# A change to a kernel

A Trainium2 kernel in raw Bass. Each change is traced through the code before it is run; then its result is given, and at the end why.

## The inputs

From the reference program:

~~~python
D_MODEL = 1024
BATCH = 1
SEQ = 128
DEPTH = 2
DEC_BATCH = 1
DEC_SEQ = 128
PAST_LEN = 128
GRID_W = 64
N_EVEN = (DEPTH + 1) // 2
N_ODD = DEPTH // 2
MLA_HEADS = 8
QK_NOPE = 64
QK_ROPE = 32
QK_HEAD = QK_NOPE + QK_ROPE
V_HEAD = 64
Q_LORA = 256
KV_LORA = 128
ROPE_THETA = 10000.0
MLA_WIDTH = MLA_HEADS * V_HEAD
SC_GROUPS = 8
SC_WIDTH = D_MODEL // 2
SC_KERNEL = 3
IN0_WIDTH = Q_LORA + KV_LORA + QK_ROPE + 3 * SC_WIDTH
IN0_SPLITS = (Q_LORA, Q_LORA + KV_LORA, Q_LORA + KV_LORA + QK_ROPE,
              Q_LORA + KV_LORA + QK_ROPE + SC_WIDTH, Q_LORA + KV_LORA + QK_ROPE + 2 * SC_WIDTH)
CONF_KERNEL = 31
D_FF = 2816
N_EXPERTS = 8
TOP_K = 2
D_FF_EXPERT = 3584
Q_BLOCK = 128
EPS = 1e-6
kernel_name = "hybrid_mla_shortconv_conformer_moe_dit_step"
~~~

The reference program's inputs, by name, type and shape:

~~~text
x_prompt: float32 [1, 128, 1024]
x_sample: float32 [1, 128, 1024]
cache_ckv: float32 [1, 1, 128, 128]
cache_kpe: float32 [1, 1, 128, 32]
c: float32 [1, 1024]
c_ctx: float32 [1024]
ada_w: float32 [2, 1024, 6144]
ada_b: float32 [2, 6144]
norm_mix: float32 [2, 1024]
norm_ffn: float32 [2, 1024]
w_in: float32 [1, 1024, 1952]
q_a_norm: float32 [1, 256]
w_qb: float32 [1, 256, 768]
kv_a_norm: float32 [1, 128]
w_kvb: float32 [1, 128, 1024]
q_norm: float32 [1, 96]
k_norm: float32 [1, 96]
w_sc: float32 [1, 3, 512]
w_o: float32 [1, 1024, 1024]
ffn_gu: float32 [1, 1024, 5632]
ffn_down: float32 [1, 2816, 1024]
conv_pw1: float32 [1, 1024, 2048]
conv_pw1_b: float32 [1, 2048]
conv_dw: float32 [1, 31, 1024]
conv_dw_b: float32 [1, 1024]
conv_ln_g: float32 [1, 1024]
conv_ln_b: float32 [1, 1024]
conv_pw2: float32 [1, 1024, 1024]
conv_pw2_b: float32 [1, 1024]
router: float32 [1, 1024, 8]
moe_gu: float32 [1, 8, 1024, 7168]
moe_down: float32 [1, 8, 3584, 1024]
~~~

## The kernel

This version passes the check below. Parts that the changes do not touch are left out, as marked.

~~~python
import concourse.bass as bass
from concourse import mybir
from contextlib import ExitStack
F32 = mybir.dt.float32
F32R = mybir.dt.float32r
I32 = mybir.dt.int32
ALU = mybir.AluOpType
ACT = mybir.ActivationFunctionType
AX = mybir.AxisListType.X
P = 128
D = 1024
KT = D // P
KH = KT // 2
TILES = 2
HEADS, NOPE, ROPE, VH = 8, 64, 32, 64
QK = NOPE + ROPE
# ... lines 17 to 21 left out
D_FF, D_FFE, EXPERTS = 2816, 3584, 8
UNIT = 256
UC = UNIT // P
# ... lines 25 to 27 left out
RAWS = 7
SPLITS = 6
DIAGS = 6
PIECE = 2048
# ... lines 32 to 49 left out
def ffn_stream(units):
    out = []
    for u in range(units):
        out += [("a", u), ("b", u)]
        if u >= 2:
            out.append(("d", u - 2))
    return out + [("d", units - 2), ("d", units - 1)]
def plan():
# ... lines 58 to 76 left out
    order.extend([("wo", h, kh) for h in (0, 1) for kh in (0, 1)])
    ada(ADA_GATE[1])
    order.extend([("ffn", k, u) for k, u in ffn_stream(D_FF // UNIT)])
    order.extend([("pw1", k, u) for u in range(4) for k in "ab"])
    ada(ADA_CONV)
    ada(ADA_GATE[2])
    order.extend([("pw2", h, kh) for h in (0, 1) for kh in (0, 1)])
    ada(ADA_GATE[3])
    return order
ORDER = plan()
STREAM = {p: n for n, p in enumerate(ORDER)}
DIRECT = [p for p in ORDER if p[0] == "ada"]
SPLIT = [p for p in ORDER if p[0] != "ada"]
NUM = {p: n for n, p in enumerate(SPLIT)}
# ... lines 91 to 104 stand in the diff
    with ctx:
        def sb(name, shape, dt=F32, where=None):
            return (where or ctx).enter_context(nc.sbuf_tensor(name, shape, dt))
        ring = ExitStack()
        raw = sb("raw", [P, RAWS, PIECE], where=ring)
        ring.close()
        low = sb("low", [P, RAWS, PIECE], F32R)
        high = sb("high", [P, SPLITS, PIECE], F32R)
        x = sb("x", [P, TILES, D])
# ... lines 114 to 116 left out
        gate = sb("gate", [P, TILES, D])
        ph = ExitStack()
        upH = sb("upH", [P, 2, UC, TILES * P], F32R, where=ph)
        upL = sb("upL", [P, 2, UC, TILES * P], F32R, where=ph)
        ph.close()
        ph = ExitStack()
        vTpad = sb("vTpad", [P, SCC, TILES, P + 2], where=ph)
        ph.close()
        sb("up_space", [P, 4 * UC * TILES * P])
# ... lines 126 to 135 left out
        ph = ExitStack()
        z0 = sb("z0", [P, TILES, Z0], where=ph)
        kv_lat = sb("kv_lat", [P, 3, KV_LORA], where=ph)
        kpe_c = sb("kpe_c", [P, ROPE], where=ph)
        kv_gain = sb("kv_gain", [P, KV_LORA], where=ph)
        q_gain = sb("q_gain", [P, QK], where=ph)
        k_gain = sb("k_gain", [P, QK], where=ph)
        vals = sb("vals", [P, 3, HEADS, VH], where=ph)
        qT = sb("qT", [QK, TILES, HEADS, P], where=ph)
        kT = sb("kT", [QK, 3, HEADS, P], where=ph)
        work = sb("work", [P, 3 * HEADS * P], where=ph)
        ph.close()
        ph = ExitStack()
        act = sb("act", [P, 2, TILES, UNIT], where=ph)
        ph.close()
        ph = ExitStack()
        ag = sb("ag", [P, 2, TILES, 512], where=ph)
        uT = sb("uT", [P, KT, TILES, P + 2 * PAD], where=ph)
        sg = sb("sg", [P, UC, TILES, P], where=ph)
        sq = sb("sq", [P, KT, TILES * P], where=ph)
        diag = sb("diag", [P, DIAGS, P], where=ph)
        stat = sb("stat", [P, 2, TILES * P], where=ph)
        pw2_b = sb("pw2_b", [1, D], where=ph)
        ph.close()
        ph = ExitStack()
        tokH = sb("tokH", [P, TILES, D], F32R, where=ph)
        tokL = sb("tokL", [P, TILES, D], F32R, where=ph)
        slotH = sb("slotH", [P, KT, P], F32R, where=ph)
# ... lines 164 to 170 stand in the diff
        route = sb("route", [P, EXPERTS, 4], where=ph)
        rt = sb("rt", [P, 16, TILES, EXPERTS], where=ph)
        ecol = sb("ecol", [P, 4], where=ph)
        gcol = sb("gcol", [P, 4], where=ph)
# ... lines 175 to 180 stand in the diff
        stage = hid[:, :, :].rearrange("p k n -> p (k n)").rearrange("p (w t n) -> p w t n", w=2, t=TILES)
        gbT = gate[:, :, :].rearrange("p t d -> p (t d)")[:, 0:SCC * TILES * P].rearrange(
            "p (c t n) -> p c t n", c=SCC, t=TILES)
        heads_raw = work[:, 0:2 * HEADS * QK].rearrange("p (s h d) -> p s h d", s=2, h=HEADS)
        heads_sq = work[:, 2 * HEADS * QK:3 * HEADS * QK].rearrange("p (h d) -> p h d", h=HEADS)
# ... lines 186 to 191 left out
        def S(name):
            if name not in sems:
                sems[name] = ctx.enter_context(nc.semaphore(name))
            return sems[name]
# ... lines 196 to 204 left out
        def cat(ap):
            return ap.rearrange("p a b -> p (a b)")
        def w_slot(ring, n, shape):
            size = 1
            for s in shape:
                size *= s
            v = ring[:, n, 0:size]
            if len(shape) == 2:
                return v.rearrange("p (a b) -> p a b", a=shape[0])
            if len(shape) == 3:
                return v.rearrange("p (a b c) -> p a b c", a=shape[0], b=shape[1])
            return v
        def low_slot(m):
            if m < N_SPLIT:
                return STREAM[SPLIT[m]] % RAWS
            return (m - N_SPLIT + N_DENSE) % RAWS
        def width(piece):
# ... lines 222 to 225 left out
            if piece[0] == "win" and piece[1] == 0:
                return KH * Z0
            return PIECE
        def gu_parts(w_gu, ff, u, kh):
# ... lines 230 to 233 left out
        def product(eng, *piece):
            eng.wait_ge(S("piece_used"), NUM[piece] + 1)
        block = ctx.enter_context(nc.Block())
        @block.sync
        def _(sp):
            def load(n, piece):
                slot, use = n % RAWS, n // RAWS
                arrived = S(f"raw_in{slot}")
                if n >= RAWS:
                    last = ORDER[n - RAWS]
                    if last in DNUM:
                        sp.wait_ge(S("direct_used"), DNUM[last] + 1)
                    else:
                        sp.wait_ge(S("piece_used"), NUM[last] + 1)
                kind = piece[0]
                if kind in ("ffn", "pw1") and piece[1] != "d":
                    w, ff = (t["ffn_gu"][0], D_FF) if kind == "ffn" else (t["conv_pw1"][0], D)
                    dst = w_slot(raw, slot, (KH, 2, UNIT))
                    g, u = gu_parts(w, ff, piece[2], "ab".index(piece[1]))
                    sp.dma_start(dst[:, :, 0, :], g).then_inc(arrived, 16)
                    sp.dma_start(dst[:, :, 1, :], u).then_inc(arrived, 16)
                    return 32
                if kind == "ffn":
                    dst = w_slot(raw, slot, (UC, D))
                    src = t["ffn_down"][0].rearrange("(u c p) n -> u p c n", p=P, c=UC)[piece[2]]
                elif kind == "ada":
                    (l, c), kh = piece[1], piece[2]
                    dst = w_slot(raw, slot, (KH, 512))
                    src = col_part(t["ada_w"][l], kh, c * 512, 512)
                elif kind == "win":
                    c0, cw = W_CHUNK[piece[1]]
                    dst = w_slot(raw, slot, (KH, cw))
                    src = col_part(t["w_in"][0], piece[2], c0, cw)
                elif kind == "qb":
                    dst = w_slot(raw, slot, (2, HEADS * QK))
                    src = t["w_qb"][0].rearrange("(k p) n -> p k n", p=P)
                elif kind == "kvb":
                    dst = w_slot(raw, slot, (1, D))
                    src = t["w_kvb"][0].rearrange("(k p) n -> p k n", p=P)
                else:
                    w = t["w_o"][0] if kind == "wo" else t["conv_pw2"][0]
                    dst = w_slot(raw, slot, (KH, 512))
                    src = col_part(w, piece[2], piece[1] * 512, 512)
                sp.dma_start(dst, src).then_inc(arrived, 16)
                return 16
            for n, piece in enumerate(ORDER):
                load(n, piece)
            def expert_load(e, first, i, free):
                kind, u = STREAM_E[i]
# ... lines 283 to 298 stand in the diff
                    last = ORDER[first + i - RAWS]
                    if last in DNUM:
                        sp.wait_ge(S("direct_used"), DNUM[last] + 1)
                    else:
                        sp.wait_ge(S("piece_used"), NUM[last] + 1)
                lead = RAWS if passes == 0 else 0
                for i in range(lead):
                    expert_load(0, first, i, lambda: dense_free(i))
                for i in range(lead, PER_E if lead else 0):
                    expert_load(0, first, i, lambda: sp.wait_ge(S("piece_used"), split + i - RAWS + 1))
                with sp.Fori(1 if lead else 0, EXPERTS) as e:
                    for i in range(PER_E):
                        expert_load(e, first, i,
                                    lambda: sp.wait_ge(S("piece_used"), e * PER_E + (split + i - RAWS + 1)))
            experts(0)
            sp.wait_ge(S("flag_ready"), 1)
            most = sp.value_load(flag[0:1, 0:1], min_val=0, max_val=TILES * P)
            with sp.If(most > 1):
                experts(1)
            sp.wait_ge(S("y_ready"), 1)
            sp.dma_start(outs[0][0], x[:, 0, :]).then_inc(S("y_out"), 16)
            sp.dma_start(outs[1][0], x[:, 1, :]).then_inc(S("y_out"), 16)
            sp.wait_ge(S("y_out"), 32)
        def loads_of(piece):
            return 2 if piece[0] in ("ffn", "pw1") and piece[1] != "d" else 1
        def arrived_value(n):
            return 16 * sum(loads_of(ORDER[m]) for m in range(n % RAWS, n + 1, RAWS))
        def slot_total(slot):
# ... lines 327 to 334 stand in the diff
        def _(pool):
            st = Steps(pool)
            st.do(pool.memset(small[:, 48:64], -0.5), "exponent")
            def inverse_root(c0, cw, need):
                pool.wait_ge(S("ms_ready"), need)
                st.mark(pool.tensor_tensor(small[:, c0:c0 + cw], small[:, c0:c0 + cw], small[:, 48:48 + cw],
                                           ALU.pow), "rstd_ready")
            def gate_bias(i):
                l, c0 = i // 2, (2 if i % 2 == 0 else 5) * D
                src = t["ada_b"][l:l + 1, c0:c0 + D].partition_broadcast(P)
# ... lines 345 to 348 left out
                for tt in range(TILES):
                    pool.dma_start(gate[:, tt, :], src).then_inc(S("gate_bias"), 16)
# ... lines 351 to 366 left out
        def _(a):
# ... lines 368 to 379 left out
            for name, src in rows.items():
                a.dma_start(prow[ROWS[name]:ROWS[name] + src.shape[0], 0, :], src).then_inc(S("rows_in"), 16)
            a.dma_start(prow[0:96, 1, :], t["ada_b"].rearrange("l (r f) -> (l r) f", f=P)).then_inc(S("rows_in"), 16)
            for half in range(2):
                src = t["conv_dw"][0].rearrange("j (r f) -> (j r) f", f=P)[half * 124:(half + 1) * 124, :]
                a.dma_start(prow[0:124, 2 + half, :], src).then_inc(S("rows_in"), 16)
# ... lines 386 to 394 left out
            def high_part(n, w=PIECE):
                m = STREAM[SPLIT[n]]
                a.wait_ge(S(f"raw_in{m % RAWS}"), arrived_value(m))
                if n >= SPLITS:
                    a.wait_ge(S("piece_used"), n - SPLITS + 1)
                a.activation(high[:, n % SPLITS, 0:w], raw[:, m % RAWS, 0:w], ACT.Copy).then_inc(S("high_ready"), 1)
# ... lines 401 to 457 left out
            def head_transposes_out(i):
                dst = qT[:, i] if i < 2 else kT[:, i - 2]
                for half in range(2):
                    a.wait_ge(S("heads_T"), 2 * i + half + 1)
                    st.mark(a.activation(cat(dst[:, half * 4:half * 4 + 4, :]), bank[0:QK, 7, :], ACT.Copy),
                            "heads_out")
            def values_out(i):
                b0 = (4, 0, 2)[i]
                a.wait_ge(S("heads_in"), 3 + i)
                src = cat(bank[:, b0:b0 + 2, :]).rearrange("p (h d) -> p h d", h=HEADS)[:, :, NOPE:]
# ... lines 468 to 524 left out
            for u in range(n_units):
# ... lines 526 to 534 left out
                for v in ([u - 1] if u >= 1 else []) + ([u] if u + 1 == n_units else []):
                    a.wait_ge(S("ffn_T"), v + 1)
                    if v >= 2:
                        a.wait_ge(S("piece_used"), NUM[("ffn", "d", v - 2)] + 1)
                    src = bank[:, 6, :].rearrange("p (t c n) -> p c t n", t=TILES, c=UC)
# ... lines 540 to 544 left out
            def glu_gate(u):
                a.wait_ge(S("pw1_T"), u + 1)
                if u:
                    a.wait_ge(S("glu_ready"), UC * u)
                for c in range(UC):
                    k = u * UC + c
                    src = bank[:, 4:6, (UC + c) * P:(UC + c + 1) * P]
# ... lines 552 to 562 left out
            for u in range(4):
# ... lines 564 to 568 left out
                for tt in range(TILES):
                    st.mark(a.activation(ag[:, u % 2, tt, :], bank[:, 2 * (u % 2) + tt, :], ACT.Copy), "ag_ready")
# ... lines 571 to 575 left out
            for k in range(DVE_TILES, KT):
                for j in range(TAPS):
# ... lines 578 to 580 left out
                    st.mark(a.activation(diag[:, i % DIAGS, :], ident, ACT.Copy,
# ... lines 582 to 593 left out
            for k in range(KT):
                st.mark(a.activation(hid[:, k, :], hid[:, k, :], ACT.Silu,
# ... lines 596 to 598 left out
            for tt in range(TILES):
                st.mark(a.activation(hidH[:, :, tt * P:(tt + 1) * P], hid4[:, :, tt, :], ACT.Copy), "hid_high")
            named("pw2", 1, 1)
            def first_expert(kind, u):
                i = NUM_E[(kind, u)]
                n, m = N_DENSE + i, N_SPLIT + i
# ... lines 605 to 615 stand in the diff
            a.wait_ge(S("top2_diff"), 1)
            st.mark(a.activation(small[:, 2:4], small[:, 0:2], ACT.Exp), "top2_exp")
            def experts(first, split, passes):
                ge = passes * EXPERTS
# ... lines 620 to 631 stand in the diff
                    n, m = first + i, split + i
                    value, per = expert_value(first, i)
                    a.wait_ge(S(f"raw_in{n % RAWS}"), e * per + value)
# ... lines 635 to 648 stand in the diff
                            part(e, *STREAM_E[i])
# ... lines 650 to 669 stand in the diff
                        a.activation(outH[:, h * 512:(h + 1) * 512], bank[:, 4 + h, :], ACT.Copy).then_inc(
                            S("out_high"), 1)
                    if not last:
                        parts(e, PER_E + LEAD - 1, PER_E + LEAD, last)
                        silu(e + 1, 0)
# ... lines 675 to 681 stand in the diff
                with a.Fori(0, EXPERTS - 1) as e:
                    body(e, False)
                body(EXPERTS - 1, True)
            experts(N_DENSE, N_SPLIT, 0)
            a.wait_ge(S("flag_ready"), 1)
            most = a.value_load(flag[0:1, 0:1], min_val=0, max_val=TILES * P)
            with a.If(most > 1):
                experts(N_DENSE + EXPERTS * PER_E, N_SPLIT + EXPERTS * PER_E, 1)
        @block.vector
        def _(v):
            st = Steps(v)
            def low_part(n, w=PIECE):
                v.wait_ge(S("high_ready"), n + 1)
                v.tensor_tensor(low[:, STREAM[SPLIT[n]] % RAWS, 0:w], raw[:, STREAM[SPLIT[n]] % RAWS, 0:w],
                                high[:, n % SPLITS, 0:w].bitcast(F32), ALU.subtract).then_inc(S("low_ready"), 1)
            def named(*piece):
                low_part(NUM[piece], width(piece))
            def mean_square(i):
                v.wait_ge(S("sum_sq"), 2 * i + 2)
                st.do(v.tensor_scalar(small[:, 0:2], small[:, 16:18], 1.0 / D, EPS, ALU.mult, ALU.add), "ms_ready")
# ... lines 702 to 719 left out
            def hidden_low(high_count):
                for tt in range(TILES):
                    v.wait_ge(S("hid_high"), high_count + tt + 1)
                    st.mark(v.tensor_tensor(hidL[:, :, tt * P:(tt + 1) * P], hid4[:, :, tt, :],
                                            hidH[:, :, tt * P:(tt + 1) * P].bitcast(F32), ALU.subtract), "hid_low")
# ... lines 725 to 732 left out
            def mod_out(chunk, b):
                l, c = chunk
                v.wait_ge(S("ada_summed"), ada_n[0])
                dst = mod[:, l, {0: 0, 1: 1, 3: 2, 4: 3}[c // 2], (c % 2) * 4:(c % 2) * 4 + 4, :]
# ... lines 737 to 739 left out
            def gate_out(chunk, b):
                c0 = (chunk[1] % 2) * 512
# ... lines 742 to 744 left out
                for tt in range(TILES):
                    dst = gate[:, tt, c0:c0 + 512]
# ... lines 747 to 809 left out
            def heads_in(i):
                dst = heads_raw[:, i % 2]
                if i >= 2:
                    v.wait_ge(S("heads_T"), 2 * (i - 1))
                if i < 2:
# ... lines 815 to 818 left out
                    src = bank[:, 2 * i:2 * i + 2, 0:4 * QK]
                    st.do(v.tensor_copy(dst.rearrange("p (a h) d -> p a (h d)", a=2), src), "heads_in")
                else:
# ... lines 822 to 827 left out
                    src = cat(bank[:, b0:b0 + 2, :]).rearrange("p (h d) -> p h d", h=HEADS)[:, :, 0:NOPE]
# ... lines 829 to 832 left out
            def heads_norm(i):
# ... lines 834 to 843 left out
                if rotate:
                    half = ROPE // 4
# ... lines 846 to 909 left out
            for c in range(SCC):
                for j in range(3):
                    w = par[:, ROWS["w_sc"] + j * SCC + c:ROWS["w_sc"] + j * SCC + c + 1]
                    src = vTpad[:, c, :, j:j + P]
                    dst = hid4[:, 4 + c, :, :]
# ... lines 915 to 953 left out
            for u in range(n_units):
# ... lines 955 to 967 left out
                for w in ([u - 1] if u >= 1 else []) + ([u] if u + 1 == n_units else []):
                    v.wait_ge(S("ffn_high"), w + 1)
                    src = bank[:, 6, :].rearrange("p (t c n) -> p c t n", t=TILES, c=UC)
# ... lines 971 to 987 left out
            def glu(u):
                v.wait_ge(S("sg_ready"), UC * (u + 1))
# ... lines 990 to 994 left out
                v.wait_ge(S("glu_ready"), UC * (u + 1))
            def conv_taps(ks, j0, j1):
                for j in range(j0, j1):
                    for k in ks:
                        dst = hid4[:, k, :, :]
                        src = uT[:, k, :, j:j + P]
# ... lines 1001 to 1039 left out
            st.do(v.tensor_scalar(stat[:, 0, :], bank[:, 0, 0:TILES * P], 1.0 / D, None, ALU.mult), "ln_part")
            st.do(v.tensor_tensor(hid[:, :, :], hid[:, :, :],
                                  stat[:, 0, :].unsqueeze(1).to_broadcast([P, KT, TILES * P]), ALU.subtract),
                  "centred")
            v.wait_ge(S("ln_sum"), 2)
            st.do(v.tensor_scalar(stat[:, 0, :], bank[:, 1, 0:TILES * P], 1.0 / D, EPS, ALU.mult, ALU.add), "ln_part")
# ... lines 1046 to 1050 left out
            v.wait_ge(S("ln_silu"), KT)
            hidden_low(10)
            named("pw2", 1, 1)
            def first_expert(kind, u):
                i = NUM_E[(kind, u)]
                n, m = N_DENSE + i, N_SPLIT + i
# ... lines 1057 to 1063 stand in the diff
            ada_rows_out(ADA_GATE[3][0], 6)
# ... lines 1065 to 1073 stand in the diff
            def wide(c0):
                return small[:, c0:c0 + TILES].unsqueeze(2).to_broadcast([P, TILES, EXPERTS])
            def first_of_max(logits, c_max, c_idx, out):
                st.do(v.tensor_reduce(small[:, c_max:c_max + TILES], r(logits), AX, ALU.max), "route_part")
                st.do(v.tensor_tensor(r(EQ), r(logits), wide(c_max), ALU.is_equal), "route_part")
                st.do(v.scalar_tensor_tensor(r(EQ), r(EQ), -float(EXPERTS), iota8, ALU.mult, ALU.add), "route_part")
# ... lines 1080 to 1089 left out
            st.do(v.tensor_tensor(small[:, 0:2], small[:, 10:12], small[:, 8:10], ALU.subtract), "top2_diff")
# ... lines 1091 to 1108 left out
            def tokens_low():
                for tt in range(TILES):
                    v.wait_ge(S("tok_high"), tt + 1)
                    st.mark(v.tensor_tensor(tokL[:, tt, :], cat(bank[:, 2 * tt:2 * tt + 2, :]),
                                            tokH[:, tt, :].bitcast(F32), ALU.subtract), "tok_low")
                v.wait_ge(S("tok_T"), TILES)
                v.wait_ge(S("logits"), 1)
                st.do(v.memset(xhat[:, :, :], 0.0), "y_part")
            def experts(first, split, passes):
                ge = passes * EXPERTS
                def pick_of(e):
                    def count(m):
                        return e * 3 + (3 * ge + m)
                    v.tensor_copy(ecol[:, :], route[:, bass.ds(e, 1), :].rearrange("p a b -> p (a b)")
# ... lines 1123 to 1127 left out
                    v.tensor_scalar(pick[:, 0, :], const[:, C_IOTA:C_IOTA + P], ecol[:, 0:1], None,
                                    ALU.is_equal).then_inc(S("ecol_ready"), 1)
                    v.tensor_scalar(pick[:, 1, :], const[:, C_IOTA:C_IOTA + P], ecol[:, 1:2], None,
                                    ALU.is_equal).then_inc(S("pick_ready"), 1)
                    v.wait_ge(S("pick_ready"), e + (ge + 1))
                def part(e, kind, u):
                    i = NUM_E[(kind, u)]
                    n, m = first + i, split + i
                    v.wait_ge(S("high_ready"), e * PER_E + (m + 1))
                    v.tensor_tensor(low[:, n % RAWS, :], raw[:, n % RAWS, :],
# ... lines 1138 to 1150 stand in the diff
                            part(e, *STREAM_E[i])
# ... lines 1152 to 1166 stand in the diff
                    for h in range(2):
                        v.wait_ge(S("out_high"), e * 2 + (2 * ge + h + 1))
                        v.tensor_tensor(outL[:, h * 512:(h + 1) * 512], bank[:, 4 + h, :],
                                        outH[:, h * 512:(h + 1) * 512].bitcast(F32), ALU.subtract).then_inc(
                                            S("out_low"), 1)
                    if not last:
                        parts(e, PER_E + LEAD - 1, PER_E + LEAD, last)
                        up(e + 1, 0)
                    v.wait_ge(S("gcol_ready"), e + (ge + 1))
                    for tt in range(TILES):
                        for h in range(2):
                            i = 2 * tt + h
                            ys = xhat[:, tt, h * 512:(h + 1) * 512]
                            v.wait_ge(S("scattered"), e * 4 + (4 * ge + i + 1))
                            v.scalar_tensor_tensor(ys, bank[:, 4 + i, :], gcol[:, 2 + tt:3 + tt], ys, ALU.mult,
                                                   ALU.add).then_inc(S("y_part"), 1)
                    v.wait_ge(S("y_part"), e * 4 + (4 * ge + 5))
                pick_of(0)
                if passes:
                    parts(0, 0, LEAD)
                else:
                    tokens_low()
                    gate_out(ADA_GATE[3][1], 4)
                    parts(0, 3, LEAD)
                up(0, 0)
# ... lines 1192 to 1196 left out
            with v.If(most > 1):
                experts(N_DENSE + EXPERTS * PER_E, N_SPLIT + EXPERTS * PER_E, 1)
# ... lines 1199 to 1203 left out
        def _(pe):
# ... lines 1205 to 1207 left out
            def mm3(out, xh, xl, wh, wl, start, stop):
                pe.matmul(out, xh, wh, start=start, stop=False)
                pe.matmul(out, xh, wl, start=False, stop=False)
                return pe.matmul(out, xl, wh, start=False, stop=stop)
            ada_n, ada_outs = [0], [0]
            def ada_rows(chunk, b):
                for kh in range(2):
                    m = STREAM[("ada", chunk, kh)]
                    pe.wait_ge(S(f"raw_in{m % RAWS}"), arrived_value(m))
# ... lines 1217 to 1247 left out
            def linear(pieces, cw, out_bank):
                for kh, piece in enumerate(pieces):
                    n = NUM[piece]
                    taken(n)
                    for k in range(KH):
                        kk = kh * KH + k
# ... lines 1254 to 1258 left out
                    last.then_inc(S("piece_used"), 1)
# ... lines 1260 to 1310 left out
            last.then_inc(S("piece_used"), 1)
# ... lines 1312 to 1317 left out
            def keys_values(j):
# ... lines 1319 to 1327 left out
                else:
                    last.then_inc(S("piece_used"), 1)
            def heads_transposed(i):
                pe.wait_ge(S("heads_normed"), i + 1)
                for half in range(2):
                    if i or half:
                        pe.wait_ge(S("heads_out"), 2 * i + half)
# ... lines 1335 to 1382 left out
            for h in range(HEADS):
                for j, src in enumerate((2, 1)):
                    c0 = (h % 2) * 256 + j * P
# ... lines 1386 to 1388 left out
            def prob_T(g):
# ... lines 1390 to 1392 left out
                for m in range(4):
                    if g < 2:
                        src = prob_c[:, 4 * g + m, :]
                    else:
                        hh, j = divmod(4 * (g - 2) + m, 2)
                        src = prob_l[:, hh, j * P:(j + 1) * P]
# ... lines 1399 to 1451 left out
            def gate_up(u, kh, n):
                taken(n)
                for k in range(KH):
                    kk = kh * KH + k
                    for tt in range(TILES):
                        sl = slice(tt * P, (tt + 1) * P)
                        last = mm3(bank[:, tt, :], hidH[:, kk, sl], hidL[:, kk, sl],
                                   w_slot(high, n % SPLITS, (KH, 512))[:, k, :],
                                   w_slot(low, low_slot(n), (KH, 512))[:, k, :], kk == 0, kk == KT - 1)
                last.then_inc(S("piece_used"), 1)
            n_units = D_FF // UNIT
            def ffn_T(u):
                pe.wait_ge(S("ffn_act"), TILES * (u + 1))
                if u:
                    pe.wait_ge(S("ffn_low"), UC * u)
# ... lines 1467 to 1471 left out
            def ffn_down(u):
                n = NUM[("ffn", "d", u)]
                taken(n)
                pe.wait_ge(S("ffn_low"), UC * (u + 1))
# ... lines 1476 to 1483 left out
                last.then_inc(S("piece_used"), 1)
# ... lines 1485 to 1504 left out
            def pw1_T(u):
                pe.wait_ge(S("ag_ready"), TILES * (u + 1))
                if u:
                    pe.wait_ge(S("glu_ready"), UC * u)
# ... lines 1509 to 1515 left out
            for u in range(4):
                if u >= 2:
                    pe.wait_ge(S("ag_ready"), TILES * (u - 1))
                for kh in range(2):
                    n = NUM[("pw1", "ab"[kh], u)]
                    taken(n)
                    for k in range(KH):
                        kk = kh * KH + k
# ... lines 1524 to 1528 left out
                    last.then_inc(S("piece_used"), 1)
# ... lines 1530 to 1592 left out
            for h in range(2):
                for kh in range(2):
                    n = NUM[("pw2", h, kh)]
                    taken(n)
                    for k in range(KH):
                        kk = kh * KH + k
                        for tt in range(TILES):
                            sl = slice(tt * P, (tt + 1) * P)
                            last = mm3(bank[:, 2 + 2 * tt + h, :], hidH[:, kk, sl], hidL[:, kk, sl],
                                       w_slot(high, n % SPLITS, (KH, 512))[:, k, :],
                                       w_slot(low, low_slot(n), (KH, 512))[:, k, :], False, kk == KT - 1)
                    last.then_inc(S("piece_used"), 1)
# ... lines 1605 to 1617 left out
            for tt in range(TILES):
                for k in range(KT):
                    last = pe.transpose(bank[:, 2 * tt + k // 4, (k % 4) * P:(k % 4 + 1) * P],
                                        hid[:, k, tt * P:(tt + 1) * P], ident)
# ... lines 1622 to 1630 left out
            st.mark(pe.matmul(bank[:, 6, 2 * EXPERTS:3 * EXPERTS], ones, rt[:, M, 1], start=False, stop=True),
                    "slots")
            ada_read()
            gate_sum(4)
            pe.wait_ge(S("flag_ready"), 1)
# ... lines 1636 to 1642 stand in the diff
                            pe.wait_ge(S("tok_low"), TILES)
                        for kh in range(2):
# ... lines 1645 to 1705 stand in the diff
                    pe.wait_ge(S("back_ready"), e + (ge + 1))
                    pe.wait_ge(S("out_low"), e * 2 + (2 * ge + 2))
                    for tt in range(TILES):
                        for h in range(2):
                            b = 4 + 2 * tt + h
                            pe.matmul(bank[:, b, :], backR[:, tt, :], outH[:, h * 512:(h + 1) * 512],
                                      start=True, stop=False)
                            pe.matmul(bank[:, b, :], backR[:, tt, :], outL[:, h * 512:(h + 1) * 512],
# ... lines 1714 to 1720 stand in the diff
                with pe.Fori(0, EXPERTS - 1) as e:
                    body(e, False)
                body(EXPERTS - 1, True)
            experts(N_DENSE, N_SPLIT, 0)
            most = pe.value_load(flag[0:1, 0:1], min_val=0, max_val=TILES * P)
            with pe.If(most > 1):
                experts(N_DENSE + EXPERTS * PER_E, N_SPLIT + EXPERTS * PER_E, 1)
NAMES = ["x_prompt", "x_sample", "cache_ckv", "cache_kpe", "c", "c_ctx", "ada_w", "ada_b", "norm_mix", "norm_ffn",
         "w_in", "q_a_norm", "w_qb", "kv_a_norm", "w_kvb", "q_norm", "k_norm", "w_sc", "w_o", "ffn_gu", "ffn_down",
         "conv_pw1", "conv_pw1_b", "conv_dw", "conv_dw_b", "conv_ln_g", "conv_ln_b", "conv_pw2", "conv_pw2_b",
         "router", "moe_gu", "moe_down"]
def constants():
# ... lines 1733 to 1742 left out
    for axis, pos in enumerate((i // grid_w, i % grid_w)):
# ... lines 1744 to 1754 left out
def kernel(**inputs):
# ... lines 1756 to 1761 left out
    t = {name: nc.dram_tensor(name, arr.shape, F32, kind="ExternalInput").ap() for name, arr in arrays.items()}
    shapes = [(1, P, D), (1, P, D), (1, 1, P, KV_LORA), (1, 1, P, ROPE)]
    outs = [nc.dram_tensor(f"out{i}", s, F32, kind="ExternalOutput").ap() for i, s in enumerate(shapes)]
# ... lines 1765 to 1767 left out
~~~

## The check

Each version is built for the chip and then run in the instruction-level simulator with its race detector on. The run must end, and the outputs must be finite and agree with the reference within bounds. A version can fail by a data race, a semaphore race, a deadlock, NaN or inf, wrong values, a read of memory that it has not written, or a refusal by the build. The simulator fills memory that was never written with NaN and refuses most reads of bytes that still belong to an earlier tile.

## Change 1, to the kernel above

~~~diff
--- before.py
+++ after.py
@@ -91,14 +91,22 @@
 DNUM = {p: n for n, p in enumerate(DIRECT)}
 N_DENSE = len(ORDER)
 N_SPLIT = len(SPLIT)
-UNITS_E = D_FFE // UNIT
-STREAM_E = ffn_stream(UNITS_E)
+WIDE = 512
+WC = WIDE // P
+KQ = 2
+UNITS_E = D_FFE // WIDE
+def expert_stream():
+    out = []
+    for u in range(UNITS_E):
+        out += [("gu0", u), ("gu1", u), ("gu2", u), ("gu3", u)]
+        if u:
+            out += [("dn0", u - 1), ("dn1", u - 1)]
+    return out + [("dn0", UNITS_E - 1), ("dn1", UNITS_E - 1)]
+STREAM_E = expert_stream()
 NUM_E = {p: n for n, p in enumerate(STREAM_E)}
 PER_E = len(STREAM_E)
 assert PER_E % RAWS == 0 and PER_E % SPLITS == 0
 LEAD = 6
-def ahead(u):
-    return 3 * u + 4 if u else LEAD
 W_CHUNK = {0: (0, Z0), 1: (Z0, SC), 2: (Z0 + SC, SC), 3: (Z0 + 2 * SC, SC)}
 def build(nc, t, outs):
     ctx = ExitStack()
@@ -164,7 +172,7 @@
         slotL = sb("slotL", [P, KT, P], F32R, where=ph)
         outH = sb("outH", [P, D], F32R, where=ph)
         outL = sb("outL", [P, D], F32R, where=ph)
-        eact = sb("eact", [P, 2, UNIT], where=ph)
+        eact = sb("eact", [P, 2, WIDE], where=ph)
         pick = sb("pick", [P, TILES, P], where=ph)
         pickR = sb("pickR", [P, TILES, P], F32R, where=ph)
         backR = sb("backR", [P, TILES, P], F32R, where=ph)
@@ -175,6 +183,8 @@
         flag = sb("flag", [1, 1], I32, where=ph)
         ph.close()
         bank = ctx.enter_context(nc.psum_tensor("bank", [P, 8, 512], F32))
+        e_upH = upH[:, :, :, :].rearrange("p b c n -> p b (c n)").rearrange("p b (c n) -> p b c n", c=WC)
+        e_upL = upL[:, :, :, :].rearrange("p b c n -> p b (c n)").rearrange("p b (c n) -> p b c n", c=WC)
         ident = const[:, C_ID:C_ID + P]
         hid4 = hid[:, :, :].rearrange("p k (t n) -> p k t n", t=TILES)
         xhat = hid[:, :, :].rearrange("p k n -> p (k n)").rearrange("p (t d) -> p t d", t=TILES)
@@ -283,16 +293,17 @@
                 slot = (first + i) % RAWS
                 arrived = S(f"raw_in{slot}")
                 free()
-                if kind == "d":
+                if kind in ("dn0", "dn1"):
                     src = t["moe_down"][0].rearrange("e (u c p) n -> e u p c n", p=P, c=UC)
-                    sp.dma_start(w_slot(raw, slot, (UC, D)), src[bass.ds(e, 1), u]).then_inc(arrived, 16)
+                    half = int(kind[2])
+                    sp.dma_start(w_slot(raw, slot, (UC, D)), src[bass.ds(e, 1), 2 * u + half]).then_inc(arrived, 16)
                 else:
-                    kh = "ab".index(kind)
-                    v = t["moe_gu"][0].rearrange("e (h k p) n -> e h p k n", p=P, k=KH)[bass.ds(e, 1), kh]
-                    dst = w_slot(raw, slot, (KH, 2, UNIT))
-                    c0 = u * UNIT
-                    sp.dma_start(dst[:, :, 0, :], v[:, :, :, c0:c0 + UNIT]).then_inc(arrived, 16)
-                    sp.dma_start(dst[:, :, 1, :], v[:, :, :, D_FFE + c0:D_FFE + c0 + UNIT]).then_inc(arrived, 16)
+                    q = int(kind[2])
+                    v = t["moe_gu"][0].rearrange("e (q k p) n -> e q p k n", p=P, k=KQ)[bass.ds(e, 1), q]
+                    dst = w_slot(raw, slot, (KQ, 2, WIDE))
+                    c0 = u * WIDE
+                    sp.dma_start(dst[:, :, 0, :], v[:, :, :, c0:c0 + WIDE]).then_inc(arrived, 16)
+                    sp.dma_start(dst[:, :, 1, :], v[:, :, :, D_FFE + c0:D_FFE + c0 + WIDE]).then_inc(arrived, 16)
             def experts(passes):
                 first, split = N_DENSE + passes * EXPERTS * PER_E, N_SPLIT + passes * EXPERTS * PER_E
                 def dense_free(i):
@@ -327,8 +338,8 @@
             return 16 * sum(loads_of(ORDER[m]) for m in range(slot, N_DENSE, RAWS))
         def expert_value(first, i):
             slot = (first + i) % RAWS
-            within = sum(16 if STREAM_E[m][0] == "d" else 32 for m in range(i + 1) if (first + m) % RAWS == slot)
-            per = sum(16 if STREAM_E[m][0] == "d" else 32 for m in range(PER_E) if (first + m) % RAWS == slot)
+            within = sum(16 if STREAM_E[m][0] in ("dn0", "dn1") else 32 for m in range(i + 1) if (first + m) % RAWS == slot)
+            per = sum(16 if STREAM_E[m][0] in ("dn0", "dn1") else 32 for m in range(PER_E) if (first + m) % RAWS == slot)
             passes = (first - N_DENSE) // (EXPERTS * PER_E)
             return slot_total(slot) + passes * EXPERTS * per + within, per
         @block.gpsimd
@@ -605,11 +616,11 @@
                 a.wait_ge(S(f"raw_in{n % RAWS}"), expert_value(N_DENSE, i)[0])
                 a.wait_ge(S("piece_used"), m - SPLITS + 1)
                 a.activation(high[:, m % SPLITS, :], raw[:, n % RAWS, :], ACT.Copy).then_inc(S("high_ready"), 1)
-            first_expert("a", 0)
+            first_expert("gu0", 0)
             squares(3)
-            first_expert("b", 0)
+            first_expert("gu1", 0)
             modulate_latents(3)
-            first_expert("a", 1)
+            first_expert("gu2", 0)
             for tt in range(TILES):
                 a.wait_ge(S("tok_T"), tt + 1)
                 st.mark(a.activation(tokH[:, tt, :], cat(bank[:, 2 * tt:2 * tt + 2, :]), ACT.Copy), "tok_high")
@@ -620,12 +631,12 @@
                 def picked(e):
                     a.wait_ge(S("pick_ready"), e + (ge + 1))
                     a.activation(pickR[:, :, :], pick[:, :, :], ACT.Copy).then_inc(S("pickR_ready"), 1)
-                def gather_out(e):
+                def gather_out(e, b_high):
                     for part, dst in enumerate((slotH, slotL)):
                         for kh in range(2):
                             i = 2 * part + kh
                             a.wait_ge(S("gathered"), e * 4 + (4 * ge + i + 1))
-                            a.activation(cat(dst[:, kh * KH:(kh + 1) * KH, :]), bank[:, (6, 0)[part] + kh, :],
+                            a.activation(cat(dst[:, kh * KH:(kh + 1) * KH, :]), bank[:, (b_high, 0)[part] + kh, :],
                                          ACT.Copy).then_inc(S("slot_ready"), 1)
                 def part(e, kind, u):
                     i = NUM_E[(kind, u)]
@@ -635,14 +646,14 @@
                     a.wait_ge(S("piece_used"), e * PER_E + (m - SPLITS + 1))
                     a.activation(high[:, m % SPLITS, :], raw[:, n % RAWS, :], ACT.Copy).then_inc(S("high_ready"), 1)
                 def silu(e, u):
-                    a.wait_ge(S("piece_used"), e * PER_E + (split + NUM_E[("b", u)] + 1))
-                    a.activation(eact[:, u % 2, :], bank[:, u % 2, 0:UNIT], ACT.Silu).then_inc(S("e_silu"), 1)
+                    a.wait_ge(S("piece_used"), e * PER_E + (split + NUM_E[("gu3", u)] + 1))
+                    a.activation(eact[:, u % 2, :], bank[:, 2 * (u % 2), :], ACT.Silu).then_inc(S("e_silu"), 1)
                 def act_high(e, w):
                     a.wait_ge(S("e_T"), e * UNITS_E + (ge * UNITS_E + w + 1))
                     if w >= 2:
-                        a.wait_ge(S("piece_used"), e * PER_E + (split + NUM_E[("d", w - 2)] + 1))
-                    a.activation(upH[:, w % 2, :, 0:P], bank[:, 2 + w % 2, 0:UNIT].rearrange(
-                        "p (c n) -> p c n", c=UC), ACT.Copy).then_inc(S("e_high"), 1)
+                        a.wait_ge(S("piece_used"), e * PER_E + (split + NUM_E[("dn1", w - 2)] + 1))
+                    a.activation(e_upH[:, w % 2, :, :], bank[:, 6 + w % 2, :].rearrange(
+                        "p (c n) -> p c n", c=WC), ACT.Copy).then_inc(S("e_high"), 1)
                 def parts(e, i0, i1, last=True):
                     for i in range(i0, i1):
                         if i < PER_E:
@@ -650,20 +661,20 @@
                         elif not last:
                             part(e + 1, *STREAM_E[i - PER_E])
                 def body(e, last):
-                    for u in range(1, UNITS_E):
-                        parts(e, ahead(u - 1), ahead(u), last)
-                        silu(e, u)
-                        act_high(e, u - 1)
-                        if u == 5:
+                    for u in range(UNITS_E):
+                        if u:
+                            parts(e, 6 * u + 4, 6 * u + 6, last)
+                            silu(e, u)
+                        if u == 3:
                             a.wait_ge(S("back_T"), e + (ge + 1))
-                            a.activation(cat(backR[:, :, :]), bank[:, 6, 0:TILES * P], ACT.Copy).then_inc(
+                            a.activation(cat(backR[:, :, :]), bank[:, 7, 0:TILES * P], ACT.Copy).then_inc(
                                 S("back_ready"), 1)
-                        if u == 7 and not last:
+                        parts(e, 6 * u + 6, 6 * u + (10 if u + 1 < UNITS_E else 8), last)
+                        act_high(e, u)
+                        if u == 5 and not last:
                             picked(e + 1)
-                    parts(e, ahead(UNITS_E - 1), PER_E + 2, last)
-                    act_high(e, UNITS_E - 1)
                     if not last:
-                        gather_out(e + 1)
+                        gather_out(e + 1, 2)
                     parts(e, PER_E + 2, PER_E + LEAD - 1, last)
                     for h in range(2):
                         a.wait_ge(S("piece_used"), e * PER_E + (split + PER_E))
@@ -675,7 +686,7 @@
                 if passes:
                     parts(0, 0, LEAD)
                 picked(0)
-                gather_out(0)
+                gather_out(0, 6)
                 if not passes:
                     parts(0, 3, LEAD)
                 silu(0, 0)
@@ -1057,7 +1068,7 @@
                 v.wait_ge(S("high_ready"), m + 1)
                 v.tensor_tensor(low[:, n % RAWS, :], raw[:, n % RAWS, :],
                                 high[:, m % SPLITS, :].bitcast(F32), ALU.subtract).then_inc(S("low_ready"), 1)
-            first_expert("a", 0)
+            first_expert("gu0", 0)
             product(v, "pw2", 1, 1)
             v.wait_ge(S("hid_low"), 12)
             residual()
@@ -1065,9 +1076,9 @@
             gain_scale(3)
             mean_square(3)
             rms_scale(10)
-            first_expert("b", 0)
+            first_expert("gu1", 0)
             modulate_context(3)
-            first_expert("a", 1)
+            first_expert("gu2", 0)
             LG, M1, EQ, MASK1, LG2, MASK2, G, M, TMP, POS = range(10)
             r = lambda i: rt[:, i]
             iota8 = const[:, C_IOTA:C_IOTA + EXPERTS].unsqueeze(1).to_broadcast([P, TILES, EXPERTS])
@@ -1138,13 +1149,13 @@
                                     high[:, m % SPLITS, :].bitcast(F32), ALU.subtract).then_inc(S("low_ready"), 1)
                 def up(e, u):
                     v.wait_ge(S("e_silu"), e * UNITS_E + (ge * UNITS_E + u + 1))
-                    v.tensor_tensor(eact[:, u % 2, :], eact[:, u % 2, :], bank[:, u % 2, UNIT:2 * UNIT],
+                    v.tensor_tensor(eact[:, u % 2, :], eact[:, u % 2, :], bank[:, 2 * (u % 2) + 1, :],
                                     ALU.mult).then_inc(S("e_act"), 1)
                 def act_low(e, w):
                     v.wait_ge(S("e_high"), e * UNITS_E + (ge * UNITS_E + w + 1))
-                    v.tensor_tensor(upL[:, w % 2, :, 0:P],
-                                    bank[:, 2 + w % 2, 0:UNIT].rearrange("p (c n) -> p c n", c=UC),
-                                    upH[:, w % 2, :, 0:P].bitcast(F32), ALU.subtract).then_inc(S("e_low"), 1)
+                    v.tensor_tensor(e_upL[:, w % 2, :, :],
+                                    bank[:, 6 + w % 2, :].rearrange("p (c n) -> p c n", c=WC),
+                                    e_upH[:, w % 2, :, :].bitcast(F32), ALU.subtract).then_inc(S("e_low"), 1)
                 def parts(e, i0, i1, last=True):
                     for i in range(i0, i1):
                         if i < PER_E:
@@ -1152,15 +1163,15 @@
                         elif not last:
                             part(e + 1, *STREAM_E[i - PER_E])
                 def body(e, last):
-                    for u in range(1, UNITS_E):
-                        parts(e, ahead(u - 1), ahead(u), last)
-                        up(e, u)
-                        act_low(e, u - 1)
-                        if u == 5 and not last:
+                    for u in range(UNITS_E):
+                        if u:
+                            parts(e, 6 * u + 4, 6 * u + 6, last)
+                            up(e, u)
+                        parts(e, 6 * u + 6, 6 * u + (10 if u + 1 < UNITS_E else 8), last)
+                        act_low(e, u)
+                        if u == 4 and not last:
                             v.wait_ge(S("back_T"), e + (ge + 1))
                             pick_of(e + 1)
-                    parts(e, ahead(UNITS_E - 1), PER_E + 2, last)
-                    act_low(e, UNITS_E - 1)
                     parts(e, PER_E + 2, PER_E + LEAD - 1, last)
                     v.tensor_copy(gcol[:, :], route[:, bass.ds(e, 1), :].rearrange("p a b -> p (a b)")
                                   ).then_inc(S("gcol_ready"), 1)
@@ -1636,7 +1647,7 @@
             pe.wait_ge(S("ada4_ready"), ada_n[0])
             def experts(first, split, passes):
                 ge = passes * EXPERTS
-                def gather(e):
+                def gather(e, b_high):
                     pe.wait_ge(S("pickR_ready"), e + (ge + 1))
                     for part, src in enumerate((tokH, tokL)):
                         if part:
@@ -1645,61 +1656,63 @@
                             for k in range(KH):
                                 kk = kh * KH + k
                                 for tt in range(TILES):
-                                    last = pe.matmul(bank[:, (6, 0)[part] + kh, k * P:(k + 1) * P],
+                                    last = pe.matmul(bank[:, (b_high, 0)[part] + kh, k * P:(k + 1) * P],
                                                      src[:, tt, kk * P:(kk + 1) * P], pickR[:, tt, :],
                                                      start=tt == 0, stop=tt == TILES - 1)
                             last.then_inc(S("gathered"), 1)
                 def ready(e, m):
                     pe.wait_ge(S("low_ready"), e * PER_E + (m + 1))
-                def gate_up(e, u):
-                    for kh, kind in enumerate("ab"):
-                        m = split + NUM_E[(kind, u)]
+                def gate_up(e, u, quarters):
+                    for q in quarters:
+                        m = split + NUM_E[(f"gu{q}", u)]
                         ready(e, m)
-                        for k in range(KH):
-                            kk = kh * KH + k
-                            last = mm3(bank[:, u % 2, :], slotH[:, kk, :], slotL[:, kk, :],
-                                       w_slot(high, m % SPLITS, (KH, 512))[:, k, :],
-                                       w_slot(low, low_slot(m), (KH, 512))[:, k, :], kk == 0, kk == KT - 1)
+                        for k in range(KQ):
+                            kk = q * KQ + k
+                            for g in range(2):
+                                last = mm3(bank[:, 2 * (u % 2) + g, :], slotH[:, kk, :], slotL[:, kk, :],
+                                           w_slot(high, m % SPLITS, (KQ, 2, WIDE))[:, k, g, :],
+                                           w_slot(low, low_slot(m), (KQ, 2, WIDE))[:, k, g, :],
+                                           kk == 0, kk == KT - 1)
                         last.then_inc(S("piece_used"), 1)
                 def gate_up_first(e):
                     pe.wait_ge(S("slot_ready"), e * 4 + (4 * ge + 4))
-                    gate_up(e, 0)
+                    gate_up(e, 0, range(4))
                 def e_T(e, u):
                     pe.wait_ge(S("e_act"), e * UNITS_E + (ge * UNITS_E + u + 1))
-                    if u >= 2:
-                        pe.wait_ge(S("e_low"), e * UNITS_E + (ge * UNITS_E + u - 1))
-                    for c in range(UC):
-                        last = pe.transpose(bank[:, 2 + u % 2, c * P:(c + 1) * P],
+                    if u == 3:
+                        pe.wait_ge(S("back_ready"), e + (ge + 1))
+                    for c in range(WC):
+                        last = pe.transpose(bank[:, 6 + u % 2, c * P:(c + 1) * P],
                                             eact[:, u % 2, c * P:(c + 1) * P], ident)
                     last.then_inc(S("e_T"), 1)
                 def e_down(e, u):
-                    m = split + NUM_E[("d", u)]
-                    ready(e, m)
                     pe.wait_ge(S("e_low"), e * UNITS_E + (ge * UNITS_E + u + 1))
-                    for c in range(UC):
-                        for h in range(2):
-                            last = mm3(bank[:, 4 + h, :], upH[:, u % 2, c, 0:P], upL[:, u % 2, c, 0:P],
-                                       w_slot(high, m % SPLITS, (UC, D))[:, c, h * 512:(h + 1) * 512],
-                                       w_slot(low, low_slot(m), (UC, D))[:, c, h * 512:(h + 1) * 512],
-                                       u == 0 and c == 0, u == UNITS_E - 1 and c == UC - 1)
-                    last.then_inc(S("piece_used"), 1)
+                    for half in range(2):
+                        m = split + NUM_E[(f"dn{half}", u)]
+                        ready(e, m)
+                        for c in range(UC):
+                            cc = half * UC + c
+                            for h in range(2):
+                                last = mm3(bank[:, 4 + h, :], e_upH[:, u % 2, cc, :], e_upL[:, u % 2, cc, :],
+                                           w_slot(high, m % SPLITS, (UC, D))[:, c, h * 512:(h + 1) * 512],
+                                           w_slot(low, low_slot(m), (UC, D))[:, c, h * 512:(h + 1) * 512],
+                                           u == 0 and cc == 0, u == UNITS_E - 1 and cc == WC - 1)
+                        last.then_inc(S("piece_used"), 1)
                 def body(e, last_expert):
                     for u in range(1, UNITS_E):
-                        gate_up(e, u)
+                        gate_up(e, u, (0, 1))
+                        if u == 1:
+                            pe.wait_ge(S("y_part"), e * 4 + (4 * ge + 1))
                         e_T(e, u - 1)
-                        if u == 2:
-                            pe.wait_ge(S("y_part"), e * 4 + (4 * ge + 1))
-                        if u >= 2:
-                            e_down(e, u - 2)
                         if u == 3:
                             for tt in range(TILES):
-                                last = pe.transpose(bank[:, 6, tt * P:(tt + 1) * P], pick[:, tt, :], ident)
+                                last = pe.transpose(bank[:, 7, tt * P:(tt + 1) * P], pick[:, tt, :], ident)
                             last.then_inc(S("back_T"), 1)
+                        gate_up(e, u, (2, 3))
+                        e_down(e, u - 1)
                     e_T(e, UNITS_E - 1)
                     if not last_expert:
-                        pe.wait_ge(S("back_ready"), e + (ge + 1))
-                        gather(e + 1)
-                    e_down(e, UNITS_E - 2)
+                        gather(e + 1, 2)
                     e_down(e, UNITS_E - 1)
                     if not last_expert:
                         gate_up_first(e + 1)
@@ -1714,7 +1727,7 @@
                                       start=False, stop=True).then_inc(S("scattered"), 1)
                 if passes:
                     pe.wait_ge(S("y_part"), 4 * ge + 1)
-                gather(0)
+                gather(0, 6)
                 if not passes:
                     ada_read()
                 gate_up_first(0)
~~~

### Trace

1. The hunks in order.
 - Stream: `UNITS_E` = 3584/512 = 7. `STREAM_E` has gu0..gu3 and dn0, dn1 per unit. `ahead` is removed.
 - SBUF: `eact` grows from 2 to 4 KiB per partition. `e_upH`/`e_upL` are new views of `upH`/`upL`.
 - SP: new DMA slices of `moe_gu` and `moe_down`. `expert_value` counts 16 or 32 by the new kinds.
 - ACT: `gather_out` takes a bank, `silu` reads bank 0 or 2, `act_high` reads bank 6 or 7, `backR` comes from bank 7, and the loop is reordered.
 - DVE: `up`, `act_low` and the loop change to match, and `pick_of` runs at u == 4.
 - PE: the gather bank changes; gate/up use banks 0..3 and e_T banks 6/7; back_T moves to bank 7; waits on `e_low`, `y_part` and `back_ready` move.

2. Stream indices. Unit 0 is 0..3. Unit u≥1 has gu at 6u-2..6u+1, and dn(u-1) is at 6u+2, 6u+3. Unit 6 has gu 34..37, dn5 is 38, 39 and dn6 is 40, 41. `PER_E` = 42, divisible by 7 and 6, so the assert holds and slots repeat per expert.
 PE consumption: gate_up_first 0..3; trip 1 takes 4, 5, then 6, 7, then 8, 9; trip 6 takes 34..39; the tail takes 40, 41. Same order as the stream, so counting `piece_used` by index is sound.

3. Loads. `e (q k p) n` with p=128, k=2 gives q=4 over 1024 rows. Each half is [128, 2, 512] into `dst[:, :, 0, :]` or `dst[:, :, 1, :]`; the slot holds 2·2·512 = 2048 = PIECE. The greatest column end is 3584+3072+512 = 7168, within the tensor if it is 2·D_FFE wide. Down index `2 * u + half` reaches 13 of 14 blocks. gu issues two DMAs (32) and dn one (16), as `expert_value` counts. `loads_of` serves only ORDER. The first pieces "gu0","gu1","gu2" of unit 0 are indices 0, 1, 2, the same as before, so `parts(0, 3, LEAD)` follows on.

4. Does the ACT/DVE part order cover every piece once? Lead 0..5; u=0: 6..9; u=1: 10, 11, silu, 12..15; u=6: 40, 41, silu, then 42, 43 (next expert, or skipped on the last); then 44..46 and 47. DVE lists the same ranges. Complete: the next expert has its six lead pieces.

5. Could the high ring deadlock? `part` i waits for piece i-6.
 - u=0: 6..9 need 0..3, from gate_up_first.
 - act_high(0) needs e_T(0), behind pieces 4, 5 (already split), `y_part` and `up(0)`; all earlier.
 - u=1: 10, 11 need 4, 5. silu(1) needs piece 7, split at u=0. 12..15 need 6..9, and 8, 9 need e_low(0), issued in DVE's trip 0.
 - u=6: 40, 41 need 34, 35; 42, 43 need 36, 37; both were split at u=5.
 - Tail: 44..46 need 38, 39, 40. Piece 40 needs act_low(6), which DVE issues before its 44. `gather_out(e + 1, 2)` precedes ACT's 44, and PE's gather needs only pickR and tok_low, so it closes. 47 needs 41.
 - gate_up_first(e+1) needs `slot_ready` and 42..45, all supplied. silu(e+1,0) and up(e+1,0) follow; then scatter and the y accumulation. No cycle.
 - The SP ring waits for piece i-7, which is weaker.

6. Gate/up banks. Unit u writes banks 2(u%2) and 2(u%2)+1; `start` is at kk == 0 per bank. Is bank 0 of unit 0 still being read when unit 2 starts? e_T(0) and then e_T(1) precede... Correction: unit 2's first half starts before e_T(1), but after e_T(0), whose wait on `e_act` for u=0 covers silu and up of unit 0. Generally e_T(u) in trip u+1 precedes unit u+2. DVE reads the odd bank only after `e_silu`.
 First expert: banks 2, 3 held the token transposes. Gather's second part waits on `tok_low`, TILES, hence both reads are over before gate_up(0,1).

7. Gather for e+1 writes banks 2, 3 and 0, 1 after `e_T(e, UNITS_E - 1)`, which waited for e_act(6). Unit 6 used 0, 1 and unit 5 used 2, 3; both are drained. All four `slot_ready` precede gate_up_first, so later writes to 0..3 follow gather_out's reads. slotH is overwritten only after `gathered`, past the last gate_up in PE order; the Trainium skill (the TensorE page) states that matmuls complete in program order.

8. The wait on `e_low` was taken out of e_T; what protects banks 6/7? e_T(u) reuses the bank of u-2. It runs after e_down(u-1) for u ≤ 5 in trip u+1, and e_down(u-1) waits for e_low count u. Thus e_low(u-2) is covered. e_T(6) runs after e_down(5), likewise.
 For e_T(0) and e_T(1), the scatter of the previous expert held 6 and 7: `y_part` ≥ 4e+1 (plus 4ge) at u == 1 means all its four reads. For e=0 the memset gives 1, and bank 6 was drained through `slot_ready`.

9. back_T in bank 7, trip 3, after e_T(2) in bank 6. The previous bank 7 use, e_T(1), was drained through e_low(1), awaited by e_down(1) in trip 2. ACT copies at its u == 3. e_T(3) is the next bank 7 writer and carries `if u == 3` with `back_ready`. ACT reaches that copy after silu(3), which needs piece 19, issued before e_T(3). No cycle, no overlap. backR's earlier readers, the previous scatter, precede back_T in PE order.

10. pick: `pick_of(e + 1)` at u == 4 waits for back_T(e), the last reader; `picked` at ACT's u == 5 follows. pickR's former reader, gather(e), finished before ACT's own `gathered` waits. Inner waits of `pick_of` are partly left out but unchanged.

11. eact: silu(u) writes half u%2 after piece gu3 of u, which follows e_T(u-1), hence e_T(u-2). silu(e+1,0) follows e_T(6) through piece 45. Closed.

12. up views: upH is [2, 2, 256], so each half has 512 contiguous elements, split as 4×128. act_high writes all four chunks and act_low writes all four before e_down reads them. Reuse of a half waits for dn1 of w-2. For w=0, 1 of the next expert, e_T(e+1, w) lies after e_down(6). Chunk cc = 2·half+c meets row block 2u+half, c, so the contraction pairs agree. `stop` falls at cc == 3 of unit 6. Banks 4, 5 get no foreign `start` while the group is open; for expert 0, gate_out's bank 4 read precedes e_low(0) on DVE.

13. Scatter into 4..7: `out_low` frees 4, 5; e_down(6) already waited for e_low(6) for bank 6, and bank 7 was drained with unit 5.

14. Space. The last phase is about 41 KiB with eact at 4096; the attention phase sums to 45184 bytes over the same base. Within the old maximum. eact now also covers part of the conv phase's `pw2_b`; its first write waits on PE work long after pw2.

15. Operand legality: matmul outputs are one 512-fp32 bank; four 128-column transposes fill one bank; ACT/DVE accesses to PSUM stay single-bank fp32, one PSUM input for each DVE op in question. Counts of `e_silu`, `e_act`, `e_T`, `e_high`, `e_low` are seven per expert in both bodies, matching `UNITS_E`.

16. Nothing found stays open. The riskiest new access is back_T sharing bank 7 with e_T; the line `if u == 3:` with its `back_ready` wait, together with e_down's `e_low` wait, closes it. Forecast: the version passes; the remaining doubt is in left-out lines.

Verdict before the run: it passes the check (chance of passing: 88 in 100).

### Result

The version passed the check.

## Why change 1 passed

A near version deadlocked:

~~~text
DeadlockException: Deadlock detected!
simulate(): machine quiescent with 14 timeline(s) still parked — deadlock:
  Core 0: PE waits for ACT, ACT waits for PE.
  The program has branches, so an instruction said to be still to come may never run.
  Core 0: PE is stuck at I-8113 (Matmult, kernel.py:1685): back_ready (Sem183) is 0 and must be >= 1. ACT I-2362 (Activation, kernel.py:672) would add 1, but comes 24 instructions after I-2312, where ACT is stuck; 3 more instructions would add to it.
[cut]
~~~

From that version to this one:

~~~diff
--- before.py
+++ after.py
@@ -666,10 +666,10 @@
                             parts(e, 6 * u + 4, 6 * u + 6, last)
                             silu(e, u)
-                        parts(e, 6 * u + 6, 6 * u + (10 if u + 1 < UNITS_E else 8), last)
-                        act_high(e, u)
-                        if u == 4:
+                        if u == 3:
                             a.wait_ge(S("back_T"), e + (ge + 1))
                             a.activation(cat(backR[:, :, :]), bank[:, 7, 0:TILES * P], ACT.Copy).then_inc(
                                 S("back_ready"), 1)
+                        parts(e, 6 * u + 6, 6 * u + (10 if u + 1 < UNITS_E else 8), last)
+                        act_high(e, u)
                         if u == 5 and not last:
                             picked(e + 1)
~~~

The weak point is bank 7, which `back_T` and `e_T` now share. In trip 3 PE transposes `pick` into `bank[:, 7, ...]`; in trip 4 `e_T(e, 3)` writes that bank again. The line `if u == 3:` with its wait on `back_ready` holds the second write until ACT has copied `backR` out.

That wait is safe only if ACT makes the copy before it waits for `e_T(3)`. Here ACT's u == 3 trip runs `silu(e, 3)`, which needs piece 19, used in PE's trip 3. It then waits for `back_T` from the same trip and copies; only afterwards does `act_high(e, 3)` wait for four `e_T`.

The near version copied at u == 4, after `act_high(e, 4)`. ACT therefore had to pass `act_high(e, 3)` first, while PE held `e_T(3)` back. The message shows PE waiting for `back_ready`, at 0 and needing 1, and ACT held at I-2312 with the adding copy, I-2362, still to come. I-2312 is likely `act_high(0, 3)`: pieces 24..27 before it need only 18..21, and PE has used up to 23. The deciding rule comes from the code and the message: an in-order queue cannot reach an increment placed behind a wait that depends on it.

On a chip. No chip run of this version is shown, and a pass in the simulator leaves that open.

The trace in hindsight. The forecast was right. Step 9 decided it: it followed bank 7 from `back_T` to `e_T(3)`, and checked that ACT reaches the copy after piece 19. It left unsaid that the copy also stands before `act_high(e, 3)`, the point that separates the two versions.

Step 14 rests on the left-out Z0 and PAD. With PAD 15 (31 taps) its "now also" is wrong, because the overlap with `pw2_b` is not new: `pw2_b` starts at 33664 in the shared space, and the old `eact` at 32768..34816 already met it. Its "about 41 KiB" is also off: the last phase's tiles sum to 41124 bytes, about 40.2 KiB, still below 45184 bytes. The other indices and counts recompute as stated.

Step 10 leaned on left-out waits inside `pick_of`. The pass settles that doubt for the simulator only.

To carry over. When a PSUM bank gains a second user guarded by a new wait, check on the releasing engine that the releasing copy is issued before that engine's first wait for the guarded write.
